# A change to a kernel

A Trainium2 kernel in Tile. Each change is traced through the code before it is run; then its result is given, and at the end why.

## The inputs

From the reference program:

~~~python
D_MODEL = 1024
BATCH = 1
SEQ = 256
DEPTH = 2
N_META = 16
BLOCK = 128
PAD_LEN = BLOCK - N_META
EPS = 1e-6
NEG_INF = -1e30
N_BRANCH = 4
D_BRANCH = 256
FOX_HEADS = 4
FOX_DH = 64
MLA_HEADS = 4
MLA_NOPE = 64
MLA_ROPE = 32
MLA_DV = 64
MLA_Q_RANK = 192
MLA_KV_RANK = 128
ROPE_BASE = 10000.0
GDN_HEADS = 4
GDN_DK = 64
GDN_DV = 64
GDN_CONV = 4
GDN_CHUNK = 64
LRU_WIDTH = 256
LRU_BLOCKS = 4
LRU_CONV = 4
LRU_C = 8.0
D_FF = 2816
OFF_FOX_QKV = 0
OFF_FOX_F = OFF_FOX_QKV + 3 * FOX_HEADS * FOX_DH
OFF_MLA_CQ = OFF_FOX_F + FOX_HEADS
OFF_MLA_CKV = OFF_MLA_CQ + MLA_Q_RANK
OFF_MLA_KR = OFF_MLA_CKV + MLA_KV_RANK
OFF_GDN_QKV = OFF_MLA_KR + MLA_ROPE
OFF_GDN_A = OFF_GDN_QKV + GDN_HEADS * (2 * GDN_DK + GDN_DV)
OFF_GDN_B = OFF_GDN_A + GDN_HEADS
OFF_GDN_G = OFF_GDN_B + GDN_HEADS
OFF_LRU = OFF_GDN_G + GDN_HEADS * GDN_DV
N_IN = OFF_LRU + LRU_WIDTH
kernel_name = "hybrid_fox_mla_gdn_rglru_macaron"
~~~

The reference program's inputs, by name, type and shape:

~~~text
x: float32 [1, 256, 1024]
meta: float32 [16, 1024]
ln_ffn1: float32 [2, 1024]
ffn1_wi: float32 [2, 1024, 5632]
ffn1_wo: float32 [2, 2816, 1024]
ln_mix: float32 [2, 1024]
w_in: float32 [2, 1024, 2412]
fox_bf: float32 [2, 4]
mla_gq: float32 [2, 192]
mla_wq: float32 [2, 192, 384]
mla_gkv: float32 [2, 128]
mla_wkv: float32 [2, 128, 512]
gdn_conv: float32 [2, 4, 768]
gdn_alog: float32 [2, 4]
gdn_dtb: float32 [2, 4]
gdn_gon: float32 [2, 64]
lru_conv: float32 [2, 4, 256]
lru_conv_b: float32 [2, 256]
lru_wa: float32 [2, 4, 64, 64]
lru_ba: float32 [2, 256]
lru_wx: float32 [2, 4, 64, 64]
lru_bx: float32 [2, 256]
lru_lam: float32 [2, 256]
w_gate: float32 [2, 4, 1024, 1024]
b_gate: float32 [2, 4, 1024]
w_branch: float32 [2, 4, 256, 1024]
w_out: float32 [2, 1024, 1024]
ln_ffn2: float32 [2, 1024]
ffn2_wi: float32 [2, 1024, 5632]
ffn2_wo: float32 [2, 2816, 1024]
ln_final: float32 [1024]
~~~

## The kernel

This version passes the check below. Parts that the changes do not touch are left out, as marked.

~~~python
from contextlib import ExitStack
import numpy as np
import concourse.bass as bass
import concourse.tile as tile
from concourse import mybir
F32 = mybir.dt.float32
F32R = mybir.dt.float32r
BF16 = mybir.dt.bfloat16
AF = mybir.ActivationFunctionType
ALU = mybir.AluOpType
AX = mybir.AxisListType
P = 128
D = 1024
# ... lines 14 to 17 left out
NM = 16
T = NM + SEQ
L = 2
EPS = 1e-6
NEG = -1e30
TOK = [(0, 16), (16, 128), (144, 128)]
# ... lines 24 to 57 left out
class Prog:
# ... lines 59 to 75 left out
        self.ev = {}
# ... lines 77 to 90 left out
        self.ps = pool("ps", space=bass.MemoryType.PSUM)
# ... lines 92 to 133 left out
    def take_wait(self, c, kind, shape=None, dt=F32, name="t"):
        while not self.free[kind]:
            yield
        r = self.take(kind, shape, dt, name)
        c.t = max(c.t, r.t)
        return r
    def give(self, r, t):
        self.free[r.tag[0]].append((t, r.tag[1]))
    def const(self, shape, dt=F32, name="c"):
        n = self.name(name)
        return self.cst.tile(shape, dt, tag=n, name=n)
# ... lines 145 to 154 left out
    def V(self, c, op_, **kw):
        getattr(self.nc.vector, op_)(**kw)
        out = kw["out"]
        n = max(self._n(out), self._n(kw["in_"]) if "in_" in kw else 0)
        per = 6.4 if op_ == "reciprocal" else 1.042
        c.t = self._go("dve", c.t, 72 + n * per)
# ... lines 161 to 166 left out
        per = 2.15 if op_ == "tensor_tensor" else 3.4
# ... lines 168 to 174 left out
    def A(self, c, out, in_, func, **kw):
        self.tab(func)
        self.nc.scalar.activation(out=out, in_=in_, func=func, **kw)
        ptr = sum(1 for k in ("bias", "scale") if k in kw and not isinstance(kw[k], float))
        c.t = self._go("act", c.t, 95 + 93 * ptr + self._n(out) / 1.2)
    def pe_go(self, c, one, k, load, lag, tile=(128, 128)):
        if c.t != c.pe_out:
            c.pe_in = c.t
        s = max(self.clk["pe"], c.pe_in)
        if tile != self.pe_tile:
            s += 95.0
            self.pe_tile = tile
        if tile != (128, 128):
            one += load
        else:
            s = max(s, self.pe_last + load)
            one = max(one, load) if k > 1 else one
        self.pe_last = s + (k - 1) * one
        self.clk["pe"] = s + k * one
        c.t = c.pe_out = s + k * one + lag
    def mm(self, c, out, lhsT, rhs, start=True, stop=True, lag=True):
        self.nc.tensor.matmul(out, lhsT, rhs, start=start, stop=stop)
        n = self._n(rhs)
        k = 2 if lhsT.dtype == F32 else 1
        one = n * 0.4427 + 5.0 if lhsT.dtype == F32R else n * k / 2.4 + 3.0
        up = lambda x: 32 if x <= 32 else 64 if x <= 64 else 128
        m = self._n(lhsT)
        tile = (128, 128) if lhsT.dtype == F32R else (up(lhsT.shape[0]), up(m))
        self.pe_go(c, one, k, m / 1.2 + 5.0, 90.0 if stop and lag else 0.0, tile)
    def tr(self, c, out, in_):
        k = in_.shape[0]
        self.nc.tensor.transpose(out, in_, self.ident[:k, :k])
        self.pe_go(c, k * 2 / 2.4 + 3.0, 1, self._n(in_) / 1.2 + 5.0, 90.0, (128 if k > 64 else 64 if k > 32 else 32, 128))
# ... lines 208 to 240 left out
        for _ in range(200):
# ... lines 242 to 259 left out
    def finish(self, *cs):
        k = 0
        t0 = self.clk["pe"]
# ... lines 263 to 286 left out
        self.chunks.append(dict(segs=segs, kt=kt, stride=stride, tiles=tiles))
# ... lines 288 to 299 left out
            p += c["tiles"]
# ... lines 301 to 304 left out
    def stage(self):
# ... lines 306 to 308 left out
        kt, st = c["kt"], c["stride"]
# ... lines 310 to 322 left out
    def pump(self):
        while self.np_ < len(self.pieces):
# ... lines 325 to 342 left out
            src = self.staged[ci]
# ... lines 344 to 399 left out
    def setup(self):
        nc, i = self.nc, self.i
        c = Chain("setup")
        self.ident = self.const([P, P], F32, "ident")
        self.ones = self.const([P, P], F32, "ones")
        nc.gpsimd.memset(self.ones, 1.0)
        nc.gpsimd.affine_select(out=self.ident, in_=self.ones, pattern=[[1, P]], compare_op=ALU.is_equal,
                                fill=0.0, base=0, channel_multiplier=-1)
        self.eps = self.const([P, 1], F32, "eps")
        nc.gpsimd.memset(self.eps, EPS)
        self.g1 = self.const([P, L * KD], F32, "g1")
        rows = self.take("S", [L * KD, P], name="g1r")
        nc.scalar.dma_start(out=rows.ap, in_=i["ln_ffn1"].rearrange("l (k p) -> (l k) p", p=P))
        ps = self.take("px", name="g1p")
        c.t = 3500.0
        self.tr(c, ps[:, :L * KD], rows.ap)
# ... lines 416 to 418 left out
    def POOL(self, c, op_, *a, **kw):
        getattr(self.nc.gpsimd, op_)(*a, **kw)
        c.t = self._go("pool", c.t, 1000.0 if op_ == "dma_start" else 400.0)
    def setup_rows(self, c):
# ... lines 423 to 426 left out
        self.POOL(c, "memset", rows, 0.0)
        self.prow = {}
        r = 0
        def put(key, ap2):
# ... lines 431 to 434 left out
            while done < n:
# ... lines 436 to 438 left out
                self.POOL(c, "dma_start", out=rows[p:p + m, b, :ap2.shape[1]], in_=ap2[done:done + m])
# ... lines 440 to 449 left out
        for l in range(L):
            for x in range(2):
                yield "pool"
                self.POOL(c, "dma_start", out=rows[r:r + 1, 0, 64 * x:64 * x + 64], in_=i["gdn_gon"][l:l + 1])
# ... lines 454 to 463 left out
        self.pv = self.const([P, 2 * P], F32, "pv")
        c.t += 3000
        for b in range(2):
            ps = yield from self.take_wait(c, "px", name="pvp")
            yield "pe"
            self.tr(c, ps[:, :P], rows[:, b, :])
# ... lines 470 to 478 left out
    def setup2(self, c):
        nc, i = self.nc, self.i
        yield from self.setup_rows(c)
        bd = self.const([P, P], F32, "bd")
        yield "pool"
        self.POOL(c, "memset", bd, 0.0)
        yield "pool"
        self.POOL(c, "memset", bd[0:64, 0:64], 1.0)
        yield "pool"
        self.POOL(c, "memset", bd[64:128, 64:128], 1.0)
        self.bd = bd
        mf = self.const([P, P], F32, "mf")
        self.identb = self.const([P, P], BF16, "identb")
# ... lines 492 to 498 stand in the diff
        self.POOL(c, "affine_select", out=mf, in_=mf, pattern=[[-1, P]], compare_op=ALU.is_ge,
                                fill=NEG, base=0, channel_multiplier=1)
        yield "dve"
        self.V(c, "tensor_copy", out=self.maskq, in_=mf)
        mg = mf
        yield "pool"
        self.POOL(c, "memset", mg, 0.0)
        yield "pool"
# ... lines 507 to 524 stand in the diff
        self.mH = self.const([P, 1], F32, "mH")
        for b in range(4):
            s = slice(32 * b, 32 * b + 32)
            yield "pool"
            self.POOL(c, "affine_select", out=self.mL[s], in_=self.ones[s, 0:1], pattern=[[0, 1]], compare_op=ALU.is_ge,
                                    fill=0.0, base=15, channel_multiplier=-1)
            yield "dve"
            self.V(c, "tensor_copy", out=e32[s, 0, :], in_=self.ident[s, s])
            yield "dve"
            self.V(c, "tensor_copy", out=e32[s, 1, :], in_=st[s, s])
        yield "dve"
        self.V(c, "tensor_scalar", out=self.mH, in0=self.mL, scalar1=-1.0, scalar2=1.0, op0=ALU.mult, op1=ALU.add)
        self.eye16 = self.const([P, 16], F32, "eye16")
        self.st16 = self.const([P, 16], F32, "st16")
        for x, dst in ((0, self.eye16), (1, self.st16)):
            yield "dve"
            self.V(c, "tensor_scalar", out=dst, in0=e32[:, x, 0:16], scalar1=self.mL, scalar2=None, op0=ALU.mult)
            yield "dve"
            self.V(c, "scalar_tensor_tensor", out=dst, in0=e32[:, x, 16:32], scalar=self.mH, in1=dst, op0=ALU.mult,
# ... lines 544 to 553 stand in the diff
            yield "pool"
            self.POOL(c, "dma_start", out=self.rot[32 * b:32 * b + 32], in_=i["rot"])
        fb = self.const([P, 2 * L], F32, "fb")
        yield "pool"
        self.POOL(c, "memset", fb[96:108], 0.0)
        yield "pool"
        self.POOL(c, "dma_start", out=fb[96:100, 0:L], in_=i["fox_bf"].rearrange("l h -> h l"))
        yield "pool"
        self.POOL(c, "dma_start", out=fb[100:104, 0:L], in_=i["gdn_dtb"].rearrange("l h -> h l"))
        yield "pool"
        self.POOL(c, "dma_start", out=fb[100:104, L:2 * L], in_=i["gdn_alog"].rearrange("l h -> h l"))
        sg = self.const([P, 1], F32, "sg")
        yield "pool"
        self.POOL(c, "affine_select", out=sg[96:108], in_=self.ones[96:108, 0:1], pattern=[[0, 1]], compare_op=ALU.is_ge,
                                fill=-1.0, base=-4, channel_multiplier=1)
        yield "pool"
        self.POOL(c, "affine_select", out=sg[96:108], in_=sg[96:108], pattern=[[0, 1]], compare_op=ALU.is_ge,
                                fill=-1.0, base=7, channel_multiplier=-1)
        self.sg = sg
        self.fsb = self.const([P, L], F32, "fsb")
# ... lines 574 to 576 left out
        self.fco = self.const([P, L], F32, "fco")
        yield AF.Exp
        self.A(c, self.fco[96:108], fb[96:108, L:2 * L], AF.Exp)
# ... lines 580 to 582 left out
        cb = self.const([P, 2], F32, "cb")
        yield "pool"
        self.POOL(c, "memset", cb[:, 0:1], -LN8)
        yield "pool"
        self.POOL(c, "memset", cb[:, 1:2], -LN2H)
# ... lines 588 to 590 left out
        w = self.const([P, 3 * n], F32, "lw")
        yield "act"
        self.A(c, w[:, 0:n], lam, AF.Abs)
        yield AF.Exp
        self.A(c, w[:, n:2 * n], w[:, 0:n], AF.Exp, scale=-1.0)
        yield AF.Ln
        self.A(c, w[:, 0:n], w[:, n:2 * n], AF.Ln, bias=1.0)
# ... lines 598 to 600 left out
        self.V(c, "tensor_tensor", out=w[:, 0:n], in0=w[:, 0:n], in1=w[:, n:2 * n], op=ALU.add)
        self.lc4 = self.const([P, n], F32, "lc4")
# ... lines 603 to 608 left out
        self.wq = self.const([P, 2, 384], F32, "wq")
        self.wkv = self.const([P, 4 * P], F32, "wkv")
        yield "pool"
        self.POOL(c, "memset", self.wq[64:128, 1, :], 0.0)
        self.lw = self.const([P, 4, P], F32, "lruw")
        yield "pool"
        self.POOL(c, "memset", self.lw, 0.0)
        yield from self.small(c, 0)
    def small(self, c, l):
        i = self.i
        jobs = []
        for x, rows in ((0, slice(0, 128)), (1, slice(128, 192))):
            src = i["mla_wq"][l, rows].rearrange("p (h c) -> p h c", h=4)
            n = rows.stop - rows.start
            hd = lambda ap: ap.rearrange("p (h c) -> p h c", h=4)
            jobs.append((hd(self.wq[0:n, x, 0:256]), src[:, :, 0:64]))
            jobs.append((hd(self.wq[0:n, x, 256:384]), src[:, :, 64:96]))
        src = i["mla_wkv"][l].rearrange("p (h c) -> p h c", h=4)
        for x in range(2):
            jobs.append((self.wkv[:, 256 * x:256 * x + 256].rearrange("p (h c) -> p h c", h=4),
                         src[:, :, 64 * x:64 * x + 64]))
        for a, nm in enumerate(("lru_wa", "lru_wx")):
            for b in range(4):
                p0 = 64 * (b % 2)
                jobs.append((self.lw[p0:p0 + 64, 2 * a + b // 2, p0:p0 + 64], i[nm][l, b]))
        for o, src in jobs:
            yield "pool"
            self.POOL(c, "dma_start", out=o, in_=src)
    def begin(self):
        nc, i = self.nc, self.i
        xn = [self.take("L", [P, D], name="xn") for _ in range(2)]
        mt = self.take("L", [NM, D], name="mt")
# ... lines 641 to 647 left out
        nc.sync.dma_start(out=mt.ap, in_=i["meta"])
        for q in range(4):
            sl = slice(q * 256, q * 256 + 256)
            for b in range(2):
                nc.sync.dma_start(out=xn[b][:, sl], in_=i["x"][0, b * P:(b + 1) * P, sl])
# ... lines 653 to 667 left out
        def columns(q):
            for k in (2 * q, 2 * q + 1):
                c = Chain("x", 4500.0 + 1500 * q)
                ps = self.take("pm" if q == 1 else "px", name="xT")
                ks = slice(k * P, (k + 1) * P)
# ... lines 673 to 676 left out
        def group(q):
# ... lines 678 to 685 left out
            sl = slice(512 * (q % 2), 512 * (q % 2) + 512)
            src = wf[:, 512 * q:512 * q + 512]
# ... lines 688 to 768 left out
        ps = yield from self.take_wait(c, "px", name="nrm")
# ... lines 770 to 789 left out
        for after, j, ps, c in self.late:
# ... lines 791 to 794 left out
        ps = {}
# ... lines 796 to 833 left out
    def ffn(self, l, d, n0, nxt, last):
# ... lines 835 to 837 left out
        def slot(x):
            while len(slots) <= x:
                if len(packs) < (5 if last else self.NL):
                    pk = self.take("L", [P, 4, n], F32R, "act")
# ... lines 842 to 847 left out
        for i in range(11):
# ... lines 849 to 859 left out
            def after_u(j, ps, c, gs=gs):
                s, gc = gs[j]
# ... lines 862 to 902 left out
    def last_out(self, d, X):
# ... lines 904 to 920 left out
        for hf in range(2):
            ps = [self.take("pm", name="fo") for _ in range(2)]
            sl = slice(hf * 512, hf * 512 + 512)
# ... lines 924 to 1000 left out
    def mixer(self, l, d, n0, nxt):
        self.l, self.n0 = l, n0
        self.ev = {}
# ... lines 1004 to 1028 left out
        for item in d["seq"]:
            if item[0] == "g":
                _, b, q = item
# ... lines 1032 to 1043 left out
            else:
                _, b, q, bi = item
# ... lines 1046 to 1105 left out
        ps = {}
# ... lines 1107 to 1120 left out
        for q, ks in ((0, range(4)), (1, range(4)), (0, range(4, 6)), (0, (6, 7)), (1, range(4, 8)), (2, range(8)),
                      (3, range(8))):
# ... lines 1123 to 1137 left out
    def p_evac(self, nm, ps, c, n0=0):
        R = self.R
        if nm[:2] in ("fq", "fk"):
            dst = self.qa if nm[1] == "q" else self.ka
# ... lines 1142 to 1162 left out
        self.ev[nm] = c.t
    def conv(self, c, src, key, base, step, bias=None):
# ... lines 1165 to 1178 left out
    def put_y(self, c, b, k, src, dst0, n):
        yh, yl, _ = self.y[b, k]
# ... lines 1181 to 1197 left out
    def lru(self, c, k):
# ... lines 1199 to 1203 left out
        for a, key in enumerate(("lba", "lbx")):
            ps = yield from self.take_wait(c, "px", name="lg")
# ... lines 1206 to 1256 left out
    def attend_tile(self, c, b, ti, qt, kt, vm, vl, dk):
# ... lines 1258 to 1265 left out
        qs = slice(q0, q0 + P)
# ... lines 1267 to 1282 left out
        else:
            pr = yield from self.take_wait(c, "L", [P, 4, 276], name="pr")
# ... lines 1285 to 1320 left out
        ps = yield from self.take_wait(c, "px", name="pl")
# ... lines 1322 to 1338 left out
        h4 = lambda ap: ap.rearrange("p (h d) -> p h d", h=4)
# ... lines 1340 to 1344 left out
        ps = yield from self.take_wait(c, "px", name="ot")
# ... lines 1346 to 1366 left out
        ps = yield from self.take_wait(c, "px", name="vt")
# ... lines 1368 to 1374 left out
        ps = yield from self.take_wait(c, "px", name="vt")
# ... lines 1376 to 1389 left out
    def mla(self, c):
        l = self.l
        nc = self.nc
        yield from self.wait_ev(c, "cq1", "misc")
        cq1, misc = self.p["cq1"], self.p["misc"]
# ... lines 1395 to 1403 left out
        ps = yield from self.take_wait(c, "px", name="nq")
# ... lines 1405 to 1424 left out
        def rope(c, x, dst):
            q = slice(64, 96) if x.shape[0] == 32 else slice(0, P)
# ... lines 1427 to 1433 left out
            self.V(c, "tensor_tensor", out=dst, in0=x, in1=self.rot[q, 0, :], op=ALU.mult)
            yield "dve"
            self.V(c, "tensor_tensor", out=dst, in0=w[q, :T], in1=dst, op=ALU.add)
            self.give(w, c.t)
        def q_up(c, x):
            ps = yield from self.take_wait(c, "px", name="qu")
            s = slice(x * P, (x + 1) * P)
            yield "pe"
            self.mm(c, ps[:, :T], self.wq[:, 0, s], cq1[:, :T], True, False)
            self.mm(c, ps[:, :T], self.wq[:, 1, s], misc[:, :T], False, True)
# ... lines 1444 to 1458 left out
        def k_rope(c):
            w = yield from self.take_wait(c, "S", name="kr")
            yield from rope(c, misc[64:96, :T], w[64:96, :T])
            yield "act"
            self.A(c, kt[64:96, :, :], w[64:96, None, :T].to_broadcast([32, 4, T]), AF.Copy)
            self.give(w, c.t)
            self.ev["kr_done"] = c.t
# ... lines 1466 to 1476 left out
        ps = yield from self.take_wait(c, "px", name="nk")
        yield "pe"
        self.mm(c, ps[:, :T], self.ones, sq[:, :T])
        yield AF.Ln
        self.A(c, sq[:, :T], ps[:, :T], AF.Ln, scale=1.0 / 128, bias=self.eps)
        yield AF.Exp
        self.A(c, sq[:, :T], sq[:, :T], AF.Exp, scale=-0.5)
# ... lines 1484 to 1491 left out
        def kv_up(c, x):
# ... lines 1493 to 1499 left out
            elif x == 2:
                for y in range(2):
                    self.mm(c, ps[:, y * 256:(y + 1) * 256], ckv[:, NM + y * P:NM + (y + 1) * P], self.wkv[:, 256:512])
                yield "act"
                self.A(c, vm.ap.rearrange("p x d -> p (x d)"), ps.ap, AF.Copy)
            else:
                self.mm(c, ps[:, 0:256], ckv[:, 0:P], self.wkv[:, 256:512])
                vl = yield from self.v_left(c, ps)
                left.append(vl)
# ... lines 1509 to 1511 left out
        self.spawn("y1a", self.attend, 1, qt, kt, vm, left[0], 96, l == 0, t=c.t)
    def fab(self, c):
        l = self.l
        nc = self.nc
        yield from self.wait_ev(c, "misc")
# ... lines 1517 to 1525 stand in the diff
        self.ev["misc_z"] = c.t
        yield "act"
        self.A(c, e[q, :T], zs[q, :T], AF.Abs)
        yield AF.Exp
        self.A(c, e[q, :T], e[q, :T], AF.Exp, scale=-1.0)
        yield AF.Ln
        self.A(c, e[q, :T], e[q, :T], AF.Ln, bias=1.0)
        yield "dve"
        self.V(c, "scalar_tensor_tensor", out=sp[q, :T], in0=zs[q, :T], scalar=0.0, in1=e[q, :T], op0=ALU.max,
               op1=ALU.add)
        yield "dve"
        self.V(c, "tensor_scalar", out=lg[q, :T], in0=sp[q, :T], scalar1=self.fco[q, l:l + 1], scalar2=None,
               op0=ALU.mult)
# ... lines 1539 to 1546 stand in the diff
        for h in range(4):
# ... lines 1548 to 1616 stand in the diff
        o = yield from self.conv(c, self.p[nm], "gconv", self.l * 24 + base, 6)
        yield AF.Silu
        self.A(c, o[:, :T], o[:, :T], AF.Silu)
        self.cvt[nm] = o
        if nm[1] == "v":
            self.ev["n_" + nm] = c.t
# ... lines 1623 to 1628 left out
        ps = yield from self.take_wait(c, "px", name="l2")
# ... lines 1630 to 1634 left out
        self.A(c, sq[:, :T], ps[:, :T], AF.Ln, bias=self.eps)
        self.give(ps, c.t)
        yield AF.Exp
        if nm[1] == "q":
            self.A(c, sq[:, :T], sq[:, :T], AF.Exp, scale=-0.5, bias=self.cb[:, 0:1])
        else:
            self.A(c, sq[:, :T], sq[:, :T], AF.Exp, scale=-0.5)
# ... lines 1642 to 1644 left out
        self.ev["n_" + nm] = c.t
    def g_gate(self, c, k):
# ... lines 1647 to 1650 left out
        self.ev[f"sg{k}"] = c.t
    def g_qk(self, c):
        yield from self.wait_ev(c, "dec", "n_gk0", "n_gk1", "n_gq0", "n_gq1")
        QT = yield from self.take_wait(c, "L", [P, 8, P], name="QT")
        self.QT = QT
        for ti in (1, 2, 0):
# ... lines 1657 to 1674 stand in the diff
    def drop_dec(self, c):
        if self.dec_uses == 2:
            self.give(self.dec, max(c.t, self.ev["QT"]))
    def g_nat(self, c):
        yield from self.wait_ev(c, "ns", "n_gk0", "n_gk1", "n_gv0", "n_gv1")
        h4 = lambda ap: ap.rearrange("p (h d) -> p h d", h=4)
        self.kd, self.r = [], []
        for ti in range(3):
            a, n = TOK[ti]
            ps = yield from self.take_wait(c, "px", name="nat")
            yield "pe"
            for k in range(2):
                self.tr(c, ps[:n, k * P:(k + 1) * P], self.cvt[f"gk{k}"][:, a:a + n])
                self.tr(c, ps[:n, 256 + k * P:256 + (k + 1) * P], self.cvt[f"gv{k}"][:, a:a + n])
            kd = yield from self.take_wait(c, "S", [P, 256], name="kd")
            r = yield from self.take_wait(c, "S", [P, 256], name="r")
            yield "dve"
            self.V(c, "tensor_tensor", out=h4(kd[:n]), in0=h4(ps[:n, 0:256]),
                   in1=self.nsv(3, ti, n)[:, :, None].to_broadcast([n, 4, 64]), op=ALU.mult)
# ... lines 1694 to 1696 left out
            self.kd.append(kd)
            self.r.append(r)
            self.ev[f"nat{ti}"] = c.t
        for k in range(2):
            self.give(self.cvt[f"gv{k}"], c.t)
    def gdn(self, c):
        l = self.l
        nc = self.nc
        self.cvt = {}
        self.dec_uses = 0
        self.ncv = 0
        self.mt = yield from self.take_wait(c, "S", [16, 12, 16], name="mt")
        subs = [self.spawn("gp" + nm, self.g_prep, nm, base) for nm, base in
# ... lines 1710 to 1712 left out
        mt = self.mt
        AT = yield from self.take_wait(c, "L", [P, 8, P], name="AT")
        bc = yield from self.take_wait(c, "S", [P, 16, 12], name="bc")
        Xc = yield from self.take_wait(c, "S", [P, 16, 12], name="Xc")
        nc.gpsimd.memset(bc[:, :, 8:12], 0.0)
        yield from self.wait_ev(c, "dec", "n_gk0", "n_gk1")
        dec = self.dec
        kn = [self.cvt["gk0"], self.cvt["gk1"]]
        yield "act"
# ... lines 1722 to 1742 stand in the diff
            s = slice(32 * b, 32 * b + 32)
            o = bc[s, :, 0:8].rearrange("p i h -> p h i")
            yield "dve"
            self.V(c, "tensor_scalar", out=o, in0=AT[s, :, 32 * b:32 * b + 16], scalar1=self.mL[s], scalar2=None,
                   op0=ALU.mult)
            yield "dve"
            self.V(c, "scalar_tensor_tensor", out=o, in0=AT[s, :, 32 * b + 16:32 * b + 32], scalar=self.mH[s], in1=o,
                   op0=ALU.mult, op1=ALU.add)
        yield "dve"
        self.V(c, "tensor_copy", out=bc[0:16, :, 8:12].rearrange("p i h -> p h i"), in_=mt[:, 0:4, :])
        yield "dve"
        self.V(c, "tensor_tensor", out=bc.ap, in0=bc.ap, in1=self.st16[:, :, None].to_broadcast([P, 16, 12]),
# ... lines 1755 to 1758 left out
        for k in range(15, 0, -1):
# ... lines 1760 to 1764 left out
            self.V(c, "tensor_tensor", out=tmp[:, k:, :], in0=tmp[:, k:, :],
                   in1=bc[:, k:k + 1, :].to_broadcast([P, m, 12]), op=ALU.mult)
            yield "dve"
            self.V(c, "tensor_tensor", out=Xc[:, k:, :], in0=Xc[:, k:, :], in1=tmp[:, k:, :], op=ALU.add)
        self.give(bc, c.t)
        self.give(tmp, c.t)
        Xh = yield from self.take_wait(c, "S", [P, 8, 32], name="Xh")
        Tc = yield from self.take_wait(c, "S", [P, 8, 32], name="Tc")
        XM = yield from self.take_wait(c, "S", [16, 4, 16], name="XM")
        P1 = yield from self.take_wait(c, "S", [P, 8, 32], name="P1")
        xp = Xc[:, :, 0:8].rearrange("p i h -> p h i")
        yield "dve"
        self.V(c, "tensor_scalar", out=Xh[:, :, 0:16], in0=xp, scalar1=self.mL, scalar2=None, op0=ALU.mult)
        yield "dve"
        self.V(c, "tensor_scalar", out=Xh[:, :, 16:32], in0=xp, scalar1=self.mH, scalar2=None, op0=ALU.mult)
        fl = lambda r: r.ap.rearrange("p a b -> p (a b)")
        yield "dve"
        nc.vector.transpose(out=fl(Tc), in_=fl(Xh))
        c.t = self._go("dve", c.t, 340)
        sl = [slice(32 * b, 32 * b + 32) for b in range(4)]
# ... lines 1785 to 1792 stand in the diff
        self.give(ps, c.t)
# ... lines 1794 to 1801 stand in the diff
               op0=ALU.mult, op1=ALU.add)
        self.give(ps, c.t)
        yield "dve"
        nc.vector.transpose(out=fl(Tc), in_=fl(Xh))
        c.t = self._go("dve", c.t, 340)
# ... lines 1807 to 1810 left out
        def side(c):
# ... lines 1812 to 1814 left out
            for s in sl[:2]:
                yield "act"
                self.A(c, T64[s, :, s], Tc[s, :, :], AF.Copy)
            for s in sl:
                yield "act"
                self.A(c, XF[s, :, s], Xh[s, :, :], AF.Copy)
        sd = self.spawn("gside", side, t=c.t)
# ... lines 1822 to 1829 stand in the diff
        yield "act"
        self.A(c, P1[96:128], v[96:128], AF.Copy)
        self.give(ps, c.t)
# ... lines 1833 to 1844 stand in the diff
        self.V(c, "tensor_copy", out=T64[32:64, :, 0:32], in_=v[32:64])
        yield "act"
        self.A(c, XF[64:96, :, 96:128], v[64:96], AF.Copy)
        yield "dve"
        self.V(c, "tensor_copy", out=XF[0:32, :, 32:64], in_=v[0:32])
        self.give(ps, c.t)
        for r in (Xh, Tc, P1):
            self.give(r, c.t)
        ps = yield from self.take_wait(c, "px", name="p2")
        v = ps.ap.rearrange("p (h j) -> p h j", h=8)
        yield "pe"
        for hc in range(8):
            self.mm(c, v[64:128, hc, :], AT[0:64, hc, 64:128], T64[0:64, hc, :])
# ... lines 1858 to 1864 left out
        ps = yield from self.take_wait(c, "px", name="x2")
        v = ps.ap.rearrange("p (h j) -> p h j", h=8)
        yield "pe"
        for hc in range(8):
            self.mm(c, v[0:64, hc, :], P2[64:128, hc, :], XF[64:128, hc, 64:128])
        yield "dve"
        self.V(c, "tensor_copy", out=XF[0:64, 0:4, 64:128], in_=v[0:64, 0:4])
        yield "act"
        self.A(c, XF[0:64, 4:8, 64:128], v[0:64, 4:8], AF.Copy)
        self.give(ps, c.t)
        self.give(P2, c.t)
        self.give(AT, c.t)
# ... lines 1877 to 1903 stand in the diff
                x = XF[:, (ti - 1) * 4 + h, :] if ti else XM[:, h, :]
                self.mm(c, ps[:n, h * 64:(h + 1) * 64], x, r[:n, h * 64:(h + 1) * 64])
            yield "dve"
            self.V(c, "tensor_tensor", out=h4(r[:n]), in0=h4(ps[:n, 0:256]),
                   in1=self.nsv(4, ti, n)[:, :, None].to_broadcast([n, 4, 64]), op=ALU.mult)
            self.give(ps, c.t)
# ... lines 1910 to 1929 stand in the diff
                    self.Sold = S
                S = S2
            self.give(kd, c.t)
        while any(not x.done for x in outs):
            yield
        c.t = max([c.t] + [x.t for x in outs])
        for s in list(self.cvt.values())[:4] + [S, self.Sold, XM, XF, self.QT, mt, self.ns] + self.r:
            self.give(s, c.t)
        for k in range(2):
            self.give(self.p[f"gg{k}"], c.t)
    def gdn_out(self, c, ti, vnew, S):
        a, n = TOK[ti]
        h4 = lambda ap: ap.rearrange("p (h d) -> p h d", h=4)
# ... lines 1943 to 1959 stand in the diff
            x = self.QT[:, (ti - 1) * 4 + h, :] if ti else self.mt[:, 4 + h, :]
            self.mm(c, ps[:n, h * 64:(h + 1) * 64], x, vnew[:n, h * 64:(h + 1) * 64])
        yield "dve"
        if ti:
            self.V(c, "tensor_tensor", out=oq[:n], in0=oq[:n], in1=ps[:n, 0:256], op=ALU.add)
        else:
            self.V(c, "tensor_copy", out=oq[:n], in_=ps[:n, 0:256])
# ... lines 1967 to 1969 left out
        self.A(c, sq[:n, 0:256], oq[:n], AF.Square)
        yield "dve"
        self.V(c, "tensor_reduce", out=sq[:n, 256:260], in_=h4(sq[:n, 0:256]), axis=AX.X, op=ALU.add)
        yield AF.Ln
        self.A(c, sq[:n, 260:264], sq[:n, 256:260], AF.Ln, scale=1.0 / 64, bias=self.eps[:n])
        yield AF.Exp
        self.A(c, sq[:n, 264:268], sq[:n, 260:264], AF.Exp, scale=-0.5)
        yield "dve"
        self.V(c, "tensor_tensor", out=h4(oq[:n]), in0=h4(oq[:n]),
               in1=sq[:n, 264:268, None].to_broadcast([n, 4, 64]), op=ALU.mult)
        self.give(sq, c.t)
        ps = yield from self.take_wait(c, "px", name="ot")
        yield "pe"
        for k in range(2):
            self.tr(c, ps[:, k * P:k * P + n], oq[:n, k * P:(k + 1) * P])
        self.give(oq, c.t)
# ... lines 1986 to 1997 left out
    def build(self, nl=L, stop=None):
        plans = []
        for l in range(nl):
            lastl = l == L - 1
            n0 = NM if lastl else 0
            plans.append((self.plan_ffn(l, "ffn1_wi", "ffn1_wo", False), self.plan_mix(l, n0),
# ... lines 2004 to 2007 left out
        for l in range(nl):
            lastl = l == L - 1
            n0 = NM if lastl else 0
# ... lines 2011 to 2048 left out
~~~

## The check

Each version is built for the chip and then run in the instruction-level simulator with its race detector on. The run must end, and the outputs must be finite and agree with the reference within bounds. A version can fail by a data race, a semaphore race, a deadlock, NaN or inf, wrong values, a read of memory that it has not written, or a refusal by the build. The simulator fills memory that was never written with NaN and refuses most reads of bytes that still belong to an earlier tile. Tile gives a tile its slot at its first write; tiles of one tag take their slots in the order in which the code first writes them, while other ready work may be reordered; a deadlock over slots is found when the kernel is built.

## Change 1, to the kernel above

~~~diff
--- before.py
+++ after.py
@@ -492,7 +492,7 @@
         yield "dve"
         self.V(c, "tensor_copy", out=self.identb, in_=self.ident)
         self.maskq = self.const([P, P], BF16, "maskq")
-        self.maskk = self.const([P, P], BF16, "maskk")
+        self.maskk = self.const([P, T], BF16, "maskk")
         yield "pool"
         self.POOL(c, "memset", mf, 0.0)
         yield "pool"
@@ -507,18 +507,20 @@
         self.POOL(c, "affine_select", out=mg, in_=mg, pattern=[[1, P]], compare_op=ALU.is_ge,
                                 fill=NEG, base=0, channel_multiplier=-1)
         yield "dve"
-        self.V(c, "tensor_copy", out=self.maskk, in_=mg)
+        self.V(c, "tensor_copy", out=self.maskk[:, 0:NM], in_=mg[:, 0:NM])
+        for b in range(2):
+            yield "dve"
+            self.V(c, "tensor_copy", out=self.maskk[:, NM + b * P:NM + (b + 1) * P], in_=mg)
         st = self.const([P, P], F32, "st")
         yield "pool"
         self.POOL(c, "affine_select", out=st, in_=self.ones, pattern=[[1, P]], compare_op=ALU.is_gt,
                                 fill=0.0, base=0, channel_multiplier=-1)
         misc = self.const([P, 768], F32, "sel")
-        q = slice(96, 108)
         sel = misc[:, 0:512].rearrange("p (h c) -> p h c", h=4)
         o4 = self.ones[:, 0:1].to_broadcast([P, 4 * P]).rearrange("p (h c) -> p h c", h=4)
         yield "pool"
-        self.POOL(c, "affine_select", out=sel[q], in_=o4[q], pattern=[[-1, 4], [0, P]], compare_op=ALU.is_equal,
-                                fill=0.0, base=-4, channel_multiplier=1)
+        self.POOL(c, "affine_select", out=sel, in_=o4, pattern=[[-1, 4], [0, P]], compare_op=ALU.is_equal,
+                                fill=0.0, base=-36, channel_multiplier=1)
         self.sel = sel
         e32 = self.const([P, 2, 32], F32, "e32")
         self.mL = self.const([P, 1], F32, "mL")
@@ -544,10 +546,10 @@
                    op1=ALU.add)
         sel2 = misc[:, 512:768].rearrange("p (a c) -> p a c", a=2)
         yield "pool"
-        self.POOL(c, "affine_select", out=misc[q, 512:768].rearrange("p (h c) -> p h c", h=4),
-                                in_=self.ones[:, 0:1].to_broadcast([P, 256]).rearrange("p (h c) -> p h c", h=4)[q],
+        self.POOL(c, "affine_select", out=misc[:, 512:768].rearrange("p (h c) -> p h c", h=4),
+                                in_=self.ones[:, 0:1].to_broadcast([P, 256]).rearrange("p (h c) -> p h c", h=4),
                                 pattern=[[-1, 4], [0, 64]], compare_op=ALU.is_equal,
-                                fill=0.0, base=-4, channel_multiplier=1)
+                                fill=0.0, base=-68, channel_multiplier=1)
         self.sel2 = sel2
         self.rot = self.const([P, 2, T], F32, "rot")
         for b in range(4):
@@ -1517,9 +1519,11 @@
         q = slice(96, 108)
         misc = self.p["misc"]
         st = []
-        for _ in range(6):
+        for _ in range(5):
             st.append((yield from self.take_wait(c, "S", name="fab")))
-        zs, e, sp, lg, gc, eh = st
+        zs, e, sp, lg, pk = st
+        nc.gpsimd.memset(pk[:, :T], 0.0)
+        g, u, w = slice(32, 44), slice(64, 76), slice(0, 12)
         yield "dve"
         self.V(c, "tensor_scalar", out=zs[q, :T], in0=misc[q, :T], scalar1=self.sg[q], scalar2=self.fsb[q, l:l + 1],
                op0=ALU.mult, op1=ALU.add)
@@ -1539,8 +1543,39 @@
         yield
         for a, n in TOK:
             yield "dve"
-            self.V(c, "tensor_tensor_scan", out=gc[q, a:a + n], data0=self.ones[q, 0:1].to_broadcast([12, n]), data1=lg[q, a:a + n],
-                   initial=0.0, op0=ALU.mult, op1=ALU.add)
+            self.V(c, "tensor_tensor_scan", out=pk[g, a:a + n], data0=self.ones[q, 0:1].to_broadcast([12, n]),
+                   data1=lg[q, a:a + n], initial=0.0, op0=ALU.mult, op1=ALU.add)
+        yield AF.Exp
+        self.A(c, pk[u, :T], pk[g, :T], AF.Exp)
+        yield AF.Exp
+        self.A(c, pk[w, :T], lg[q, :T], AF.Exp)
+        for a, n in TOK:
+            yield "dve"
+            self.V(c, "tensor_scalar", out=e[g, a:a + n], in0=pk[g, a:a + n], scalar1=pk[g, a + n - 1:a + n],
+                   scalar2=-1.0, op0=ALU.subtract, op1=ALU.mult)
+        yield AF.Exp
+        self.A(c, pk[q, :T], e[g, :T], AF.Exp)
+        ps = yield from self.take_wait(c, "px", name="ns")
+        yield "pe"
+        for ti, (a, n) in enumerate(TOK):
+            self.tr(c, ps[:n, ti * P:(ti + 1) * P], pk[:, a:a + n])
+        for pr in range(2):
+            self.mm(c, ps[:, 384 + 3 * pr:387 + 3 * pr], self.sel2[:, pr, :], pk[:, 15:T:128])
+        ns = yield from self.take_wait(c, "S", name="ns")
+        for t0, k, m in ((1, 2, P), (0, 1, 16)):
+            src = ps[:m, t0 * P:(t0 + k) * P].rearrange("p (x c) -> p x c", c=32)
+            dst = ns[:m, t0 * 64:(t0 + k) * 64].rearrange("p (x c) -> p x c", c=16)
+            yield "dve"
+            self.V(c, "tensor_copy", out=dst[:, :, 4:12], in_=src[:, :, 4:12])
+            for x, o in ((0, 8), (1, 4)):
+                yield "dve"
+                self.V(c, "tensor_scalar", out=dst[:, x::4, 0:4], in0=src[:, x::4, o:o + 4], scalar1=-1.0,
+                       scalar2=None, op0=ALU.mult)
+        yield "dve"
+        self.V(c, "tensor_copy", out=ns[:, 192:198], in_=ps[:, 384:390])
+        self.give(ps, c.t)
+        self.ns = ns
+        self.ev["ns"] = c.t
         yield "dve"
         self.V(c, "tensor_tensor_scan", out=zs[96:100, :T], data0=self.ones[96:100, 0:1].to_broadcast([4, T]), data1=sp[96:100, :T],
                initial=0.0, op0=ALU.mult, op1=ALU.add)
@@ -1548,69 +1583,23 @@
             nc.gpsimd.dma_start(out=self.ka[64:65, h, :], in_=zs[96 + h:97 + h, :T])
         self.ev["ncum"] = c.t + 5000
         yield
-        eg, be = e, lg
-        for a, n in TOK:
-            yield "dve"
-            self.V(c, "tensor_scalar", out=eh[q, a:a + n], in0=gc[q, a:a + n], scalar1=gc[q, a + n - 1:a + n],
-                   scalar2=-1.0, op0=ALU.subtract, op1=ALU.mult)
-        yield AF.Exp
-        self.A(c, eg[q, :T], gc[q, :T], AF.Exp)
-        yield AF.Exp
-        self.A(c, be[q, :T], lg[q, :T], AF.Exp)
-        yield AF.Exp
-        self.A(c, eh[q, :T], eh[q, :T], AF.Exp)
-        yield
-        ps = yield from self.take_wait(c, "px", name="ns")
-        for ti, (a, n) in enumerate(TOK):
-            for x, src in enumerate((be, gc, eg, eh)):
-                o = ti * 48 + x * 12
-                yield "pe"
-                nc.tensor.transpose(ps[:n, o:o + 12], src[q, a:a + n], self.ident[q, 96:108])
-                self.pe_go(c, 13.0, 1, 107.0, 90.0)
-        for pr in range(2):
-            yield "pe"
-            self.mm(c, ps[:, 160 + 3 * pr:163 + 3 * pr], self.sel2[q, pr, :],
-                    eg[q, 15:T:128])
-        yield
-        ns = yield from self.take_wait(c, "S", name="ns")
-        for ti, m in ((0, 16), (1, P), (2, P)):
-            yield "dve"
-            self.V(c, "tensor_copy", out=ns[:m, ti * 48:ti * 48 + 48], in_=ps[:m, ti * 48:ti * 48 + 48])
-        yield "dve"
-        self.V(c, "tensor_copy", out=ns[:, 160:166], in_=ps[:, 160:166])
-        self.give(ps, c.t)
-        for ti, m in ((0, 16), (1, P), (2, P)):
-            b = ti * 48
-            yield "dve"
-            self.V(c, "tensor_scalar", out=ns[:m, b:b + 4], in0=ns[:m, b + 8:b + 12], scalar1=-1.0, scalar2=None,
-                   op0=ALU.mult)
-            yield "dve"
-            self.V(c, "tensor_scalar", out=ns[:m, b + 12:b + 16], in0=ns[:m, b + 16:b + 20], scalar1=-1.0,
-                   scalar2=None, op0=ALU.mult)
-        self.ns = ns
-        self.ev["ns"] = c.t
-        yield
         dec = yield from self.take_wait(c, "L", [P, 4, T], name="dec")
         for h in range(4):
             ps = yield from self.take_wait(c, "px", name="dc")
             yield "pe"
-            self.mm(c, ps[:, :T], self.sel[q, h, :], gc[q, :T], True, False)
-            for ti, (a, n) in enumerate(TOK):
-                yield "pe"
-                self.mm(c, ps[:, a:a + n], self.identb, self.maskk[:, :n], False, ti == 2)
-            yield
+            self.mm(c, ps[:, :T], self.sel[:, h, :], pk[:, :T], True, False)
+            self.mm(c, ps[:, :T], self.identb, self.maskk, False, True)
             for ti, (a, n) in enumerate(TOK):
                 yield AF.Exp
                 self.A(c, dec[:n, h, a:a + n], ps[:n, a:a + n], AF.Exp,
-                       bias=ns[:n, ti * 48 + 12 + h:ti * 48 + 13 + h])
+                       bias=ns[:n, ti * 64 + 16 + h:ti * 64 + 17 + h])
             self.give(ps, c.t)
-            yield
-        for s in st:
-            self.give(s, c.t)
+        for x in st:
+            self.give(x, c.t)
         self.dec = dec
         self.ev["dec"] = c.t
     def nsv(self, x, ti, n, h0=0, hs=4, step=1):
-        b = ti * 48 + (0, 12, 28, 40, 8)[x]
+        b = ti * 64 + (0, 16, 36, 52, 8)[x]
         return self.ns[:n, b + h0:b + h0 + (hs - 1) * step + 1:step]
     def g_prep(self, c, nm, base):
         yield from self.wait_ev(c, nm)
@@ -1657,18 +1646,20 @@
             if ti == 0 and self.l == L - 1:
                 continue
             a, n = TOK[ti]
+            p2 = []
             for e in range(2):
-                ps = yield from self.take_wait(c, "px", name="kq")
-                p0 = 64 * e
-                v = ps[:, 0:256].rearrange("p (x i) -> p x i", x=2)
-                yield "pe"
-                for x in range(2):
-                    self.mm(c, v[:n, x, :n], self.cvt[f"gk{x}"][p0:p0 + 64, a:a + n],
-                            self.cvt[f"gq{x}"][p0:p0 + 64, a:a + n])
+                p2.append((yield from self.take_wait(c, "px", name="kq")))
+            v = [ps[:, 0:256].rearrange("p (x i) -> p x i", x=2) for ps in p2]
+            yield "pe"
+            for h in range(4):
+                s = slice(64 * (h % 2), 64 * (h % 2) + 64)
+                self.mm(c, v[h % 2][:n, h // 2, :n], self.cvt[f"gk{h // 2}"][s, a:a + n],
+                        self.cvt[f"gq{h // 2}"][s, a:a + n])
+            for e in range(2):
                 qd = QT[:, (ti - 1) * 4 + e:(ti - 1) * 4 + e + 3:2, :] if ti else self.mt[:, 4 + e:4 + e + 3:2, :]
                 yield "dve"
-                self.V(c, "tensor_tensor", out=qd, in0=v[:n, :, :n], in1=self.dec[:n, e::2, a:a + n], op=ALU.mult)
-                self.give(ps, c.t)
+                self.V(c, "tensor_tensor", out=qd, in0=v[e][:n, :, :n], in1=self.dec[:n, e::2, a:a + n], op=ALU.mult)
+                self.give(p2[e], c.t)
         self.ev["QT"] = c.t
         self.dec_uses += 1
         self.drop_dec(c)
@@ -1722,21 +1713,21 @@
         self.A(c, Xc.ap, self.eye16[:, :, None].to_broadcast([P, 16, 12]), AF.Copy)
         for ti in (1, 2, 0):
             a, n = TOK[ti]
+            p2 = []
             for e in range(2):
-                ps = yield from self.take_wait(c, "px", name="kk")
-                p0 = 64 * e
-                v = ps[:, 0:256].rearrange("p (x i) -> p x i", x=2)
-                yield "pe"
-                for x in range(2):
-                    kk = kn[x][p0:p0 + 64, a:a + n]
-                    self.mm(c, v[:n, x, :n], kk, kk)
-                for x in range(2):
-                    h = e + 2 * x
-                    yield "dve"
-                    self.V(c, "scalar_tensor_tensor", out=AT[:, (ti - 1) * 4 + h, :] if ti else mt[:, h, :],
-                           in0=v[:n, x, :n], scalar=self.nsv(0, ti, n, h, 1),
-                           in1=dec[:n, h, a:a + n], op0=ALU.mult, op1=ALU.mult)
-                self.give(ps, c.t)
+                p2.append((yield from self.take_wait(c, "px", name="kk")))
+            v = [ps[:, 0:256].rearrange("p (x i) -> p x i", x=2) for ps in p2]
+            yield "pe"
+            for h in range(4):
+                kk = kn[h // 2][64 * (h % 2):64 * (h % 2) + 64, a:a + n]
+                self.mm(c, v[h % 2][:n, h // 2, :n], kk, kk)
+            for h in (0, 2, 1, 3):
+                yield "dve"
+                self.V(c, "scalar_tensor_tensor", out=AT[:, (ti - 1) * 4 + h, :] if ti else mt[:, h, :],
+                       in0=v[h % 2][:n, h // 2, :n], scalar=self.nsv(0, ti, n, h, 1),
+                       in1=dec[:n, h, a:a + n], op0=ALU.mult, op1=ALU.mult)
+                if h > 1:
+                    self.give(p2[h % 2], c.t)
         self.dec_uses += 1
         self.drop_dec(c)
         for b in range(4):
@@ -1785,8 +1776,8 @@
         ps = yield from self.take_wait(c, "px", name="p0")
         v = ps[:, 0:256].rearrange("p (h j) -> p h j", h=8)
         yield "pe"
-        for s in sl:
-            for hc in range(8):
+        for hc in range(8):
+            for s in sl:
                 self.mm(c, v[s, hc, :], AT[s, hc, s], Tc[s, hc, :])
         yield "act"
         self.A(c, P1.ap, v, AF.Copy)
@@ -1794,8 +1785,8 @@
         ps = yield from self.take_wait(c, "px", name="x0")
         v = ps[:, 0:256].rearrange("p (h j) -> p h j", h=8)
         yield "pe"
-        for s in sl:
-            for hc in range(8):
+        for hc in range(8):
+            for s in sl:
                 self.mm(c, v[s, hc, :], P1[s, hc, :], Xh[s, hc, :])
         yield "dve"
         self.V(c, "scalar_tensor_tensor", out=Xh[:, :, 16:32], in0=v[:, :, 16:32], scalar=self.mL, in1=Xh[:, :, 16:32],
@@ -1822,8 +1813,8 @@
         ps = yield from self.take_wait(c, "px", name="p1")
         v = ps[:, 0:256].rearrange("p (h j) -> p h j", h=8)
         yield "pe"
-        for b in (0, 2):
-            for hc in range(8):
+        for hc in range(8):
+            for b in (0, 2):
                 self.mm(c, v[sl[b + 1], hc, :], AT[sl[b], hc, sl[b + 1]], Tc[sl[b], hc, :])
         yield "dve"
         self.V(c, "tensor_copy", out=P1[32:64], in_=v[32:64])
@@ -1833,12 +1824,9 @@
         ps = yield from self.take_wait(c, "px", name="x1")
         v = ps[:, 0:256].rearrange("p (h j) -> p h j", h=8)
         yield "pe"
-        for b in (0, 2):
-            s, t_ = sl[b], sl[b + 1]
-            for hc in range(8):
-                self.mm(c, v[s, hc, :], P1[t_, hc, :], Xh[t_, hc, :])
-                if b == 0:
-                    self.mm(c, v[t_, hc, :], Xh[t_, hc, :], P1[t_, hc, :])
+        for hc in range(8):
+            for o, t_, x, y in ((sl[0], sl[1], P1, Xh), (sl[2], sl[3], P1, Xh), (sl[1], sl[1], Xh, P1)):
+                self.mm(c, v[o, hc, :], x[t_, hc, :], y[t_, hc, :])
         while not sd.done:
             yield
         yield "dve"
@@ -1877,27 +1865,28 @@
         h4 = lambda ap: ap.rearrange("p (h d) -> p h d", h=4)
         S = None
         outs = []
+        states = []
+        for _ in range(2):
+            x = yield from self.take_wait(c, "S", [P, 2, P], name="S")
+            nc.gpsimd.memset(x.ap, 0.0)
+            states.append(x)
         for ti in range(3):
             a, n = TOK[ti]
             yield from self.wait_ev(c, f"nat{ti}")
             r, kd = self.r[ti], self.kd[ti]
             if ti:
-                for e in range(2):
-                    ps = yield from self.take_wait(c, "px", name="ks")
-                    p0 = 64 * e
-                    v = ps[:, :P].rearrange("p (x d) -> p x d", x=2)
-                    yield "pe"
-                    for x in range(2):
-                        self.mm(c, v[:n, x, :], kn[x][p0:p0 + 64, a:a + n], S[p0:p0 + 64, x, :])
-                    tk = yield from self.take_wait(c, "S", [P, 2, 64], name="tk")
-                    yield "dve"
-                    self.V(c, "tensor_tensor", out=tk[:n], in0=v[:n],
-                           in1=self.nsv(2, ti, n, e, 2, 2)[:, :, None].to_broadcast([n, 2, 64]), op=ALU.mult)
-                    self.give(ps, c.t)
-                    yield "dve"
-                    self.V(c, "tensor_tensor", out=h4(r[:n])[:, e::2, :], in0=h4(r[:n])[:, e::2, :], in1=tk[:n],
-                           op=ALU.subtract)
-                    self.give(tk, c.t)
+                ps = yield from self.take_wait(c, "px", name="ks")
+                yield "pe"
+                for x in range(2):
+                    self.mm(c, ps[:n, x * P:(x + 1) * P], kn[x][:, a:a + n], S[:, x, :])
+                tk = yield from self.take_wait(c, "S", [P, 256], name="tk")
+                yield "dve"
+                self.V(c, "tensor_tensor", out=h4(tk[:n]), in0=h4(ps[:n, 0:256]),
+                       in1=self.nsv(2, ti, n)[:, :, None].to_broadcast([n, 4, 64]), op=ALU.mult)
+                self.give(ps, c.t)
+                yield "dve"
+                self.V(c, "tensor_tensor", out=r[:n], in0=r[:n], in1=tk[:n], op=ALU.subtract)
+                self.give(tk, c.t)
             ps = yield from self.take_wait(c, "px", name="vn")
             yield "pe"
             for h in range(4):
@@ -1910,20 +1899,22 @@
             if ti > 0 or l < L - 1:
                 outs.append(self.spawn("y2o", self.gdn_out, ti, r, S, t=c.t))
             if ti < 2:
-                S2 = yield from self.take_wait(c, "S", [P, 2, 64], name="S")
+                S2 = states[ti]
                 ps = yield from self.take_wait(c, "px", name="su")
                 yield "pe"
-                for h in range(4):
-                    p0 = 64 * (h % 2)
-                    self.mm(c, ps[p0:p0 + 64, (h // 2) * 64:(h // 2) * 64 + 64], kd[:n, h * 64:(h + 1) * 64],
-                            r[:n, h * 64:(h + 1) * 64])
                 for x in range(2):
-                    yield "dve"
+                    self.mm(c, ps[:, x * P:(x + 1) * P], kd[:n, x * P:(x + 1) * P], r[:n, x * P:(x + 1) * P])
+                v = ps[:, 0:256].rearrange("p (x d) -> p x d", x=2)
+                for e in range(2):
+                    s = slice(64 * e, 64 * e + 64)
                     if ti == 0:
-                        self.V(c, "tensor_copy", out=S2[:, x, :], in_=ps[:, x * 64:(x + 1) * 64])
-                    else:
-                        self.V(c, "scalar_tensor_tensor", out=S2[:, x, :], in0=S[:, x, :],
-                               scalar=self.ns[:, 160 + 3 * x + ti:161 + 3 * x + ti], in1=ps[:, x * 64:(x + 1) * 64],
+                        yield "dve"
+                        self.V(c, "tensor_copy", out=S2[s, :, s], in_=v[s, :, s])
+                        continue
+                    for x in range(2):
+                        yield "dve"
+                        self.V(c, "scalar_tensor_tensor", out=S2[s, x, s], in0=S[s, x, s],
+                               scalar=self.ns[s, 192 + 3 * x + ti:193 + 3 * x + ti], in1=v[s, x, s],
                                op0=ALU.mult, op1=ALU.add)
                 self.give(ps, c.t)
                 if S is not None:
@@ -1943,17 +1934,14 @@
         yield from self.wait_ev(c, "QT")
         oq = yield from self.take_wait(c, "S", [P, 256], name="oq")
         if ti:
-            for e in range(2):
-                ps = yield from self.take_wait(c, "px", name="qs")
-                p0 = 64 * e
-                v = ps[:, :P].rearrange("p (x d) -> p x d", x=2)
-                yield "pe"
-                for x in range(2):
-                    self.mm(c, v[:n, x, :], self.cvt[f"gq{x}"][p0:p0 + 64, a:a + n], S[p0:p0 + 64, x, :])
-                yield "dve"
-                self.V(c, "tensor_tensor", out=h4(oq[:n])[:, e::2, :], in0=v[:n],
-                       in1=self.nsv(2, ti, n, e, 2, 2)[:, :, None].to_broadcast([n, 2, 64]), op=ALU.mult)
-                self.give(ps, c.t)
+            ps = yield from self.take_wait(c, "px", name="qs")
+            yield "pe"
+            for x in range(2):
+                self.mm(c, ps[:n, x * P:(x + 1) * P], self.cvt[f"gq{x}"][:, a:a + n], S[:, x, :])
+            yield "dve"
+            self.V(c, "tensor_tensor", out=h4(oq[:n]), in0=h4(ps[:n, 0:256]),
+                   in1=self.nsv(2, ti, n)[:, :, None].to_broadcast([n, 4, 64]), op=ALU.mult)
+            self.give(ps, c.t)
         ps = yield from self.take_wait(c, "px", name="o")
         yield "pe"
         for h in range(4):
~~~

### Trace

1. The hunks in order.
- `maskk` grows from [P,P] to [P,272] bf16 and is filled by three copies from `mg`.
- `sel` and `sel2` are written on all 128 partitions, with bases -36 and -68.
- `fab`: five S tiles instead of six; a new packed tile `pk` zeroed by GpSimd; slices `g`=32:44, `u`=64:76, `w`=0:12, `q`=96:108.
- The scan writes `pk[g]`; Exp fills `pk[u]`, `pk[w]`, `pk[q]`; three full transposes and two `sel2` matmuls go into px tile "ns"; `ns` has stride 64.
- The `dec` matmuls contract over 128 partitions with one mask matmul; the bias index and `nsv` change.
- `g_qk` and the kk loop hold two px tiles at once.
- Loops p0, x0, p1 and x1 are swapped so that `hc` is outermost.
- Two zeroed block-diagonal states [P,2,128]; ks, su and qs become 128-wide matmuls.

2. Constants. The selector expression is base + partition - h. For `sel`, -36 + p - h = 0 gives p = 36+h, row 4+h of `pk[g]`; the old code picked row 4+h of `gc[q]`. For `sel2`, p = 68+h is row 4+h of `pk[u]`, the old `eg`. `maskk` columns 0:16, 16:144 and 144:272 are all written and match `TOK`. Both selectors are consistent.

3. Who writes `pk`? The memset covers `pk[:, :T]`, so the unused rows are zeros, not NaN. The scan inputs `self.ones[q]` and `lg[q]` both start at 96, and only the output moves to 32. The `tensor_scalar` has `in0=pk[g]` and `scalar1=pk[g]`, both at 32. The Exp instructions move between starts 32→64, 96→0 and 32→96, each 12 partitions. `e[g]` is written over all of 0:272 before `self.A(c, pk[q, :T], e[g, :T], AF.Exp)` reads it. Rows 0:4 of each group hold the fox rows; their coefficient comes from lines 580 to 582, which are left out. The old code exponentiated those same rows, so the values are not new.

4. The `ns` layout. The transposes fill `ps` columns 0:128 (16 partitions), 128:256 and 256:384; the matmuls fill 384:387 and 387:390, under 512. `pk[:, 15:T:128]` picks columns 15, 143 and 271. Per token tile `src` has four groups of 32 (be, gc, eg, eh) and `dst` four groups of 16.
- `dst[..., 4:12]` gives ns columns 4:12, 20:28, 36:44, 52:60.
- x=0 writes 0:4 = -be[8:12]; x=1 writes 16:20 = -gc[4:8].
- `nsv` offsets 0, 16, 36, 52, 8 map to -be, -gc, eg[4:8], eh[4:8], be[8:12]; the old 0, 12, 28, 40, 8 meant the same. All are written.
- For t0=1, k=2 the slice `x::4` takes groups 0 and 4, or 1 and 5, in both views.
- ti=0 reads only 16 partitions, which are the ones copied. `ns[:, 192:198]` fits in a tile that holds 276 columns.

5. `dec`. The first matmul starts the group over `ps[:, :272]`, and the bf16 mask matmul accumulates over the same columns on all four quadrants. The sum equals the old one. The bias column `ti * 64 + 16 + h` is -gc of head h.

6. `g_qk` and kk. Heads 0 and 2 use partitions 0:64 and write `p2[0]`; heads 1 and 3 use 64:128 and write `p2[1]`. Each row tile has its own PSUM tile. `v[e][:, x]` is head e+2x, which matches `dec[:n, e::2]`. In kk, h=2 gives back `p2[0]` after 0 and 2 are read, and h=3 gives back `p2[1]`. Could two chains each hold one px tile and wait for a second? `take_wait` does not yield while slots are free, but can between the two takes. The px count is in left-out lines, so this stays open.

7. p0 with the new order. Is one bank written from different row tiles? The order for hc=0 is s=0:32, 32:64, 64:96, 96:128. Each matmul has row tile s and output quadrant s. Row tiles differ but so do quadrants. The Trainium skill, "PSUM — Partial Sum Buffer", states that two TensorE writes from different row tiles of one tiling mode collide in one bank × quadrant, and that different quadrants of a bank are independent; it also quotes the vendor's stricter whole-bank rule. The old order already crossed row tiles within this bank at each change of s. x0 has the same shape. In p1 row tile 0 writes quadrant 1 and row tile 2 writes quadrant 3. In each of the three a quadrant has one row tile only.

8. x1. For each hc: row tile 1 writes `v[0:32]`, row tile 3 writes `v[64:96]`, row tile 1 writes `v[32:64]`. The old code produced the same three products. Quadrants 0 and 1 come from row tile 1 and quadrant 2 from row tile 3, so no quadrant has two row tiles. Every matmul is single with start and stop set; clearing bits leaves other columns' data intact.

9. States. Both are memset whole, and only the diagonal blocks `S2[s, :, s]` are written later. For ks, `kn[x][:, a:a+n]` contracts 128 rows against `S[:, x, :]`; the zero off-diagonal blocks separate heads, and output column x·128 + e·64 is head 2x+e, matching `h4` and `nsv(2, ti, n)`. qs is identical in form. For su, `kd[:n, x*P:(x+1)*P]` against `r` gives all head pairs, and only the diagonal blocks of `v` are read. At ti=1, `in0=S[s, x, s]`, the scalar `ns[s, 193+3x]` and the PSUM `v[s, x, s]` share start partition 0 or 64, with one PSUM input. Column 193+3x is eg at token 143, as the old 161+3x was.

10. State lifetimes. ti=0: S2=states[0], S is None. ti=1: S2=states[1], `self.Sold` = states[0]. Both are given back in the final list, after `outs` finish. They are taken at the point where the old code took its first state, so one more S slot is held during ti=0; `fab` holds one fewer. Each state is 1024 bytes, the size of `kd`. `maskk` adds 288 bytes per partition; the total cannot be formed.

11. GpSimd neighbours. The memsets of `pk` and the states touch SBUF only, and their readers are on other engines, ordered by tile dependencies. The `ka` DMA reads `zs`, whose scan still follows the last read of `zs` in the softplus step.

12. Weighing. No step reaches a fault on the printed lines. The riskiest new accesses are the interleaved row-tile matmuls into one bank in p0, x0, p1 and x1; `self.mm(c, v[s, hc, :], AT[s, hc, s], Tc[s, hc, :])` and its siblings keep each quadrant to one row tile, although a whole-bank rule would count them as a conflict. Second is the double px take with an unseen slot count. The forecast is a pass, with a bank conflict as the likeliest alternative.

Verdict before the run: it passes the check (chance of passing: 66 in 100).

### Result

The version passed the check. It also gave the right result on a Trainium2 chip.

## Why change 1 passed

A near version failed with a data race:

~~~text
PsumBankConflict: PSUM bank conflict (core 0): PE WRITE(kq_475_3394) and the earlier PE WRITE(kq_475_3394) both use PSUM bank 7, partitions 0-31, and nothing orders them: the earlier instruction is PE instruction #2095 and engine PE is only synchronized with PE instructions through #2066. PSUM collision: two Tensor Engine matmuls from different row tiles (stationary operands at SBUF partitions 0 and 64, tiling mode 64x128) write the same PSUM bank quadrant (partitions 0-127 and 0-127) without ordering. The PE array runs different row tiles of one tiling mode concurrently; on trn2 this is NRT error 1004 (PSUM_COLLISION) at 4 or more fp32 columns per matmul and silently wrong sums at 1-2 colum [cut]
~~~

From that version to this one:

~~~diff
--- before.py
+++ after.py
@@ -1647,14 +1647,18 @@
                 continue
             a, n = TOK[ti]
-            ps = yield from self.take_wait(c, "px", name="kq")
-            v = ps.ap.rearrange("p (h i) -> p h i", h=4)
+            p2 = []
+            for e in range(2):
+                p2.append((yield from self.take_wait(c, "px", name="kq")))
+            v = [ps[:, 0:256].rearrange("p (x i) -> p x i", x=2) for ps in p2]
             yield "pe"
             for h in range(4):
                 s = slice(64 * (h % 2), 64 * (h % 2) + 64)
-                self.mm(c, v[:n, h, :n], self.cvt[f"gk{h // 2}"][s, a:a + n], self.cvt[f"gq{h // 2}"][s, a:a + n])
-            qd = QT[:, (ti - 1) * 4:ti * 4, :] if ti else self.mt[:, 4:8, :]
-            yield "dve"
-            self.V(c, "tensor_tensor", out=qd, in0=v[:n, :, :n], in1=self.dec[:n, :, a:a + n], op=ALU.mult)
-            self.give(ps, c.t)
+                self.mm(c, v[h % 2][:n, h // 2, :n], self.cvt[f"gk{h // 2}"][s, a:a + n],
+                        self.cvt[f"gq{h // 2}"][s, a:a + n])
+            for e in range(2):
+                qd = QT[:, (ti - 1) * 4 + e:(ti - 1) * 4 + e + 3:2, :] if ti else self.mt[:, 4 + e:4 + e + 3:2, :]
+                yield "dve"
+                self.V(c, "tensor_tensor", out=qd, in0=v[e][:n, :, :n], in1=self.dec[:n, e::2, a:a + n], op=ALU.mult)
+                self.give(p2[e], c.t)
         self.ev["QT"] = c.t
         self.dec_uses += 1
@@ -1710,16 +1714,19 @@
         for ti in (1, 2, 0):
             a, n = TOK[ti]
-            ps = yield from self.take_wait(c, "px", name="kk")
-            v = ps.ap.rearrange("p (h i) -> p h i", h=4)
+            p2 = []
+            for e in range(2):
+                p2.append((yield from self.take_wait(c, "px", name="kk")))
+            v = [ps[:, 0:256].rearrange("p (x i) -> p x i", x=2) for ps in p2]
             yield "pe"
             for h in range(4):
                 kk = kn[h // 2][64 * (h % 2):64 * (h % 2) + 64, a:a + n]
-                self.mm(c, v[:n, h, :n], kk, kk)
-            for h in range(4):
+                self.mm(c, v[h % 2][:n, h // 2, :n], kk, kk)
+            for h in (0, 2, 1, 3):
                 yield "dve"
                 self.V(c, "scalar_tensor_tensor", out=AT[:, (ti - 1) * 4 + h, :] if ti else mt[:, h, :],
-                       in0=v[:n, h, :n], scalar=self.nsv(0, ti, n, h, 1),
+                       in0=v[h % 2][:n, h // 2, :n], scalar=self.nsv(0, ti, n, h, 1),
                        in1=dec[:n, h, a:a + n], op0=ALU.mult, op1=ALU.mult)
-            self.give(ps, c.t)
+                if h > 1:
+                    self.give(p2[h % 2], c.t)
         self.dec_uses += 1
         self.drop_dec(c)
~~~

The most exposed places were the `kq` and `kk` loops, which now issue four matmuls back to back with `h % 2` alternating the stationary operand between SBUF partitions 0:64 and 64:128. For ti = 1 and 2 each writes partitions 0:128, all four quadrants, so two row tiles in one bank would share every quadrant. The lines `p2.append((yield from self.take_wait(c, "px", name="kq")))` and `self.mm(c, v[h % 2][:n, h // 2, :n], ...)` prevent it: heads 0 and 2 go to `p2[0]`, heads 1 and 3 to `p2[1]`, as the kernel before the change did with one tile per `e`.

The near version wrote `v[:n, h, :n]` of a single tile. Its message names two PE writes of `kq_475_3394` in bank 7, "stationary operands at SBUF partitions 0 and 64", likely consecutive heads such as h = 0 and h = 1. Its `kk` loop has the same form; no message shows a conflict there.

The rule comes from the message and agrees with the Trainium skill, "PSUM — Partial Sum Buffer": unordered matmuls from different row tiles of one tiling mode must not write the same bank × quadrant. The vendor text quoted there is stricter, naming the whole bank. Loops p0, x0, p1 and x1 keep one row tile per quadrant; the chip run gave the right result with them.

The trace in hindsight. Step 10 is false in one clause: the two states are not taken where the old code took its first one. They are taken before the `ti` loop, while the old code took its first state inside it, after the `vn` step of ti = 0, so until that point two more S slots are held, not one; the run passed all the same. Step 6 decided it: "Each row tile has its own PSUM tile" is the line the near version lacks. Steps 7 and 8 closed the interleaved loops per quadrant, the unit the message uses. Step 12 ranked those loops as riskiest and did not name the `kq` and `kk` bank split, where the near version broke. Step 3 rested on left-out lines for the fox coefficient, step 6 on the unseen px count, step 10 on an unformed space total. The result settles the double px take and the space: the kernel built and ended. The whole-bank doubt is settled for the checker, and the chip run showed no harm.

To carry over. When a change merges or interleaves matmuls whose stationary operands start at different SBUF partitions, list row tile, PSUM tile and output quadrants for each. Two row tiles of one tiling mode that write the same quadrant, with nothing ordering them, need separate PSUM tiles.
